# A change to a kernel

A Trainium2 kernel in Tile. Each change is traced through the code before it is run; then its result is given, and at the end why.

## The inputs

From the reference program:

~~~python
D_MODEL = 2048
BATCH = 1
SEQ = 256
DEPTH = 1
GRID_W = 64
GM_GROUPS = 8
GM_HEAD = 128
GM_WIDTH = GM_GROUPS * GM_HEAD
CHUNK = 128
NA_HEADS = 16
NA_HEAD_DIM = 64
NA_WIDTH = NA_HEADS * NA_HEAD_DIM
NA_KR = 8
NA_KC = 16
N_BRANCH = 2
IN_COLS = 2 * GM_WIDTH + 3 * NA_WIDTH + N_BRANCH * D_MODEL
D_FF = 5504
CONV_W = 3
RMS_EPS = 1e-6
LN_EPS = 1e-5
NEG_INF = -1e30
kernel_name = "hybrid_gmlp_natten_convffn_encoder"
_drawn_inputs = setup_inputs
def setup_inputs(seed: int = 0) -> dict:
    key = jax.random.key(seed)
    ks = jax.random.split(key, 17)
    f32 = jnp.float32
    n = lambda k, s: jax.random.normal(k, s, f32)
    return {
        "x": n(ks[0], (BATCH, SEQ, D_MODEL)),
        "norm_mix": 1.0 + 0.1 * n(ks[1], (DEPTH, D_MODEL)),
        "w_in": n(ks[2], (DEPTH, D_MODEL, IN_COLS)) * D_MODEL ** -0.5,
        "gm_ln_g": 1.0 + 0.1 * n(ks[3], (DEPTH, GM_WIDTH)),
        "gm_ln_b": 0.01 * n(ks[4], (DEPTH, GM_WIDTH)),
        "gm_w_s": n(ks[5], (DEPTH, GM_GROUPS, CHUNK, CHUNK)) * CHUNK ** -0.5,
        "gm_b_s": 1.0 + 0.1 * n(ks[6], (DEPTH, GM_GROUPS, CHUNK)),
        "na_rpb": 0.5 * n(ks[7], (DEPTH, NA_HEADS, 2 * NA_KR - 1, 2 * NA_KC - 1)),
        "w_branch": n(ks[8], (DEPTH, GM_WIDTH + NA_WIDTH, D_MODEL)) * GM_WIDTH ** -0.5,
        "w_out": n(ks[9], (DEPTH, D_MODEL, D_MODEL)) * D_MODEL ** -0.5,
        "norm_ffn": 1.0 + 0.1 * n(ks[10], (DEPTH, D_MODEL)),
        "w_up": n(ks[11], (DEPTH, D_MODEL, 2 * D_FF)) * D_MODEL ** -0.5,
        "conv_k": n(ks[12], (DEPTH, CONV_W, 2 * D_FF)) * CONV_W ** -0.5,
        "conv_b": 0.01 * n(ks[13], (DEPTH, 2 * D_FF)),
        "w_down": n(ks[14], (DEPTH, D_FF, D_MODEL)) * D_FF ** -0.5,
        "norm_final": 1.0 + 0.1 * n(ks[15], (D_MODEL,)),
    }
def setup_inputs(seed=0):
    import zlib
    import numpy as np
    out = dict(_drawn_inputs(seed))
    spreads = {}
    factors = {'gm_ln_b': 8.0, 'conv_b': 8.0}
    for name, (base, spread) in spreads.items():
        noise = np.random.default_rng([zlib.crc32(name.encode()), seed]).standard_normal(out[name].shape)
        drawn = base * np.exp(spread * noise) if base else spread * noise
        out[name] = __import__('jax').numpy.asarray(drawn.astype(out[name].dtype))
    for name, factor in factors.items():
        out[name] = (out[name] * factor).astype(out[name].dtype)
    return out
~~~

## The kernel

This version passes the check below. Parts that the changes do not touch are left out, as marked.

~~~python
from contextlib import ExitStack
import concourse.bass as bass
import concourse.tile as tile
from concourse import mybir
from concourse._compat import with_exitstack
from concourse.masks import make_identity
F32 = mybir.dt.float32
F32R = mybir.dt.float32r
AF = mybir.ActivationFunctionType
OP = mybir.AluOpType
AX = mybir.AxisListType
PSUM = bass.MemoryType.PSUM
T = 256
D = 2048
NT = T // 128
KD = D // 128
GMW = 1024
GMG = 8
HEADS = 16
NAW = 1024
DFF = 5504
NF = DFF // 128
IN_COLS = 2 * GMW + 3 * NAW + 2 * D
U0, V0, Q0, K0, VA0, GA0, GB0 = 0, 1024, 2048, 3072, 4096, 5120, 7168
RPB_R, RPB_C = 15, 31
NEG = -1e30
ROWS = T // 64
NBLK = 4
WIN = 32
WIN0 = (0, 8, 24, 32)
UNION = 40
HPG = 4
RUN = (ROWS - 1) * RPB_C + WIN
RMS_EPS = 1e-6
LN_EPS = 1e-5
LOAD_AHEAD = 5
SPLIT_AHEAD = 3
WAKE = (9, 8)
@with_exitstack
def trunk_kernel(ctx, tc, x, norm_mix, w_in, ln_g, ln_b, w_s, b_s, rpb, w_branch, w_out,
                 norm_ffn, w_up, conv_k, conv_b, w_down, norm_final, out):
    nc = tc.nc
    ctx.enter_context(tc.manual_schedule())
    def pool(name, side="left", bufs=1, space=None):
        kw = {} if space is None else {"space": space}
        st = ExitStack()
        p = st.enter_context(tc.tile_pool(name=name, bufs=bufs, side=side, reuse_waits="tile", **kw))
        return p, st
    def keep(name, side="left", bufs=1, space=None):
        p, st = pool(name, side, bufs, space)
        ctx.push(st)
        return p
    psum = keep("psum", bufs=8, space=PSUM)
    const = keep("const")
    wpool = keep("weights")
    tmp = keep("tmp")
    hpool = keep("hT")
    ypool, y_st = pool("yT", "right")
    junk = tmp.tile([128, 512], F32, name="junk")
    def bank():
        return psum.tile([128, 512], F32, name="bank")
    pieces = []
    def plan(src, row0, nk, blocks):
        first = len(pieces)
        for k in range(0, nk, 2):
            pieces.append((src, row0 + k * 128, min(2, nk - k), blocks))
        return first
    raw, split_t = {}, {}
    n_loaded = [0]
    n_split = [0]
    first = {}
    def load_to(n):
        while n_loaded[0] < min(n, len(pieces)):
            i = n_loaded[0]
            n_loaded[0] += 1
            if i in preload:
                for f in preload[i]:
                    f()
            src, r0, kn, (c0, cn, nb, cs) = pieces[i]
            w = wpool.tile([128, 2, 512], F32, name="wraw", bufs=LOAD_AHEAD)
            ld = src.shape[-1]
            if i == 0:
                for k in range(kn):
                    if k:
                        load_x(256, 256)
                    nc.sync.dma_start(w[:, k, :cn], src[r0 + k * 128:r0 + (k + 1) * 128, c0:c0 + cn])
            elif nb == 1:
                nc.sync.dma_start(
                    w[:, :kn, :cn],
                    bass.AP(tensor=src.tensor, offset=src.offset + r0 * ld + c0,
                            ap=[[ld, 128], [128 * ld, kn], [1, cn]]))
            else:
                for b in range(nb):
                    nc.sync.dma_start(
                        w[:, :kn, b * cn:(b + 1) * cn],
                        bass.AP(tensor=src.tensor, offset=src.offset + r0 * ld + c0 + b * cs,
                                ap=[[ld, 128], [128 * ld, kn], [1, cn]]))
            raw[i] = w
    def split_to(n):
        while n_split[0] < min(n, len(pieces)):
            i = n_split[0]
            n_split[0] += 1
            src, r0, kn, (c0, cn, nb, cs) = pieces[i]
            w = raw.pop(i)
            h = wpool.tile([128, 2, 512], F32R, name="whi", bufs=SPLIT_AHEAD + 1)
            l = wpool.tile([128, 2, 512], F32R, name="wlo", bufs=SPLIT_AHEAD + 1)
            m = cn * nb
            def part(k):
                nc.scalar.activation(h[:, k, :m], w[:, k, :m], AF.Copy)
                nc.vector.tensor_sub(l[:, k, :m], w[:, k, :m], h[:, k, :m].bitcast(F32))
            if i:
                part(slice(0, kn))
            else:
                part(slice(0, 1))
                first["rest"] = lambda: part(slice(1, 2))
            split_t[i] = (h, l)
    tasks = {}
    preload = {}
    def at(i, f):
        tasks.setdefault(i, []).append(f)
    cur = [0]
    midway = {}
    def run_tasks(i):
        while tasks.get(i):
            tasks[i].pop(0)()
    def begin(i):
        cur[0] = i
        load_to(i + LOAD_AHEAD)
        if i == 0:
            gm_turn()
            split_to(1)
        if i < 5:
            run_tasks(i)
            split_to(i + 2 if i < 4 else i + SPLIT_AHEAD + 1)
        else:
            split_to(i + SPLIT_AHEAD + 1)
            run_tasks(i)
    def natural(src, row0, nk, c0, cn, acts, done):
        n0 = plan(src, row0, nk, (c0, cn, 1, 0))
        return ("nat", n0, nk, cn, acts, done)
    def stationary(src, row0, nk, c0, cn, nb, cs, acts, done):
        n0 = plan(src, row0, nk, (c0, cn, nb, cs))
        return ("ws", n0, nk, cn * nb, acts, done)
    def spread_products(g, ps, i, h, l):
        kind, n0, nk, m, acts, done = g
        k0 = 2 * (i - n0)
        def high(k):
            for b, p in enumerate(ps):
                nc.tensor.matmul(p, h[:, k - k0, b * 128:(b + 1) * 128], acts(k), start=k == 0, stop=k == nk - 1)
        def low(k):
            for b, p in enumerate(ps):
                nc.tensor.matmul(p[:, :T], l[:, k - k0, b * 128:(b + 1) * 128], acts(k)[:, 0, :],
                                 start=False, stop=False)
        for k in range(k0, min(k0 + 2, nk)):
            for f in (high, low) if k < nk - 1 else (low, high):
                f(k)
    def products(g, ps, i, b, h, l):
        kind, n0, nk, m, acts, done = g
        k0 = 2 * (i - n0)
        for kk in range(min(2, nk - k0)):
            k = k0 + kk
            a = acts(k)
            st, sp = k == 0, k == nk - 1
            p = ps[b][:, :m]
            xh = a[:, 0, b * 128:(b + 1) * 128]
            xl = a[:, 1, b * 128:(b + 1) * 128]
            nc.tensor.matmul(p, xh, h[:, kk, :m], start=st, stop=False)
            nc.tensor.matmul(p, xl, h[:, kk, :m], start=False, stop=False)
            nc.tensor.matmul(p, xh, l[:, kk, :m], start=False, stop=sp)
    def run_group(g, by_block=0):
        kind, n0, nk, m, acts, done = g
        nblk = NT if kind == "nat" else m // 128
        n1 = n0 + (nk + 1) // 2
        ps = None
        for i in range(n0, n1 - by_block):
            begin(i)
            h, l = split_t.pop(i)
            if ps is None:
                ps = [bank() for _ in range(nblk)]
            if kind == "ws":
                spread_products(g, ps, i, h, l)
                continue
            for b in range(nblk):
                if b == 1 and i in midway:
                    midway.pop(i)()
                products(g, ps, i, b, h, l)
        if not by_block:
            done(ps, n1)
            return
        for b in range(nblk):
            for i in range(n1 - by_block, n1):
                if b == 0:
                    begin(i)
                products(g, ps, i, b, *split_t[i])
            done(ps, b)
    def finish_tasks():
        i = cur[0] + 1
        while any(tasks.values()):
            run_tasks(i)
            i += 1
    ident = const.tile([128, 128], F32)
    make_identity(nc, ident)
    xin, xin_st = pool("xin")
    xs = xin.tile([128, NT, D], F32)
    def load_x(c0, n):
        nc.sync.dma_start(xs[:, :, c0:c0 + n],
                          bass.AP(tensor=x.tensor, offset=x.offset + c0, ap=[[D, 128], [128 * D, NT], [1, n]]))
    def rows(src, off, n):
        return bass.AP(tensor=src.tensor, offset=src.offset + off, ap=[[128, n], [1, 128]])
    def vec_T(name, src, off, n, dst, queue=None):
        t = xin.tile([n, 128], F32, name=name)
        def load():
            (queue or nc.sync).dma_start(t, rows(src, off, n))
        def go():
            p = bank()
            nc.tensor.transpose(p[:, :n], t, ident[:n, :n])
            nc.vector.tensor_copy(dst, p[:, :n])
        return load, go
    gmix = const.tile([128, KD], F32)
    gffn = const.tile([128, KD], F32)
    ck = const.tile([128, 4, 2 * NF], F32)
    gm_load, gm_turn = vec_T("gm_rows", norm_mix, 0, KD, gmix, nc.scalar)
    gm_load()
    ws_raw = xin.tile([128, GMG, 128], F32)
    def load_ws():
        nc.sync.dma_start(ws_raw, bass.AP(tensor=w_s.tensor, offset=w_s.offset,
                                          ap=[[128, 128], [128 * 128, GMG], [1, 128]]))
    one = const.tile([128, 1], F32)
    nc.vector.memset(one, 1.0)
    def sqrt_ready():
        nc.scalar.activation(one, one, AF.Sqrt)
    sqrt_ready()
    wake = bank()
    def keep_awake(n):
        for _ in range(n):
            nc.tensor.transpose(wake[:, :128], ident, ident)
    keep_awake(WAKE[0])
    late = [vec_T("gf_rows", norm_ffn, 0, KD, gffn)]
    for j in range(3):
        late.append(vec_T(f"ck_rows{j}", conv_k, j * 2 * DFF, 2 * NF, ck[:, j, :]))
    late.append(vec_T("cb_rows", conv_b, 0, 2 * NF, ck[:, 3, :]))
    def rstd(name, ssum, n, eps):
        w = ssum.shape[-1]
        a = const.tile([128, w], F32, name=name + "_a")
        r = const.tile([128, w], F32, name=name + "_r")
        s = const.tile([128, w], F32, name=name + "_s")
        nc.vector.tensor_scalar(a, ssum, 1.0 / n, float(eps), op0=OP.mult, op1=OP.add)
        nc.scalar.activation(s, a, AF.Sqrt)
        nc.vector.reciprocal(r, s)
        nc.vector.tensor_mul(s, r, r)
        nc.vector.tensor_mul(s, s, a)
        nc.vector.tensor_scalar(s, s, -0.5, 1.5, op0=OP.mult, op1=OP.add)
        nc.vector.tensor_mul(r, r, s)
        return r
    def bcast_cols(name, r):
        rb = const.tile([128, T], F32, name=name)
        p = bank()
        for t in range(NT):
            nc.tensor.matmul(p[:, t * 128:(t + 1) * 128], r[:, t:t + 1].to_broadcast([128, 128]), ident,
                             start=True, stop=True)
        nc.scalar.activation(rb, p[:, :T], AF.Copy)
        return rb
    def split_pair(p, dsts, gs):
        for kk in range(2):
            nc.scalar.activation(dsts[kk][:, 0, :], p[:, kk * T:(kk + 1) * T], AF.Copy,
                                 scale=1.0 if gs is None else gs[:, kk:kk + 1])
        for kk in range(2):
            hi, lo, v = dsts[kk][:, 0, :].bitcast(F32), dsts[kk][:, 1, :], p[:, kk * T:(kk + 1) * T]
            if gs is None:
                nc.vector.tensor_sub(lo, v, hi)
            else:
                nc.vector.scalar_tensor_tensor(lo, v, gs[:, kk:kk + 1], hi, op0=OP.mult, op1=OP.subtract)
    def split_plain(p, dst):
        nc.scalar.activation(dst[:, 0, :], p, AF.Copy)
        nc.vector.tensor_sub(dst[:, 1, :], p, dst[:, 0, :].bitcast(F32))
    xT = [hpool.tile([128, 2, T], F32R, name=f"h{k}") for k in range(KD)]
    def x_chunk(c):
        p = bank()
        for kk in range(2):
            k = c * 2 + kk
            for t in range(NT):
                nc.tensor.transpose(p[:, kk * T + t * 128:kk * T + (t + 1) * 128],
                                    xs[:, t, k * 128:(k + 1) * 128], ident)
        split_pair(p, xT[2 * c:2 * c + 2], gmix[:, 2 * c:2 * c + 2])
    yT = [ypool.tile([128, 2, T], F32R, name=f"y{k}") for k in range(KD)]
    groups = []
    st1 = {}
    gm_pool = {}
    def ev_vg(j):
        def done(ps, i):
            if j == 0:
                at(i + 2, lambda: gelu_v(ps, i))
            else:
                gelu_v(ps, i)
        def gelu_v(ps, i):
            G = gm_pool["p"]
            if j == 0:
                gm_pool["v"] = [G.tile([128, GMW], F32, name=f"vg{t}") for t in range(NT)]
                gm_pool["sum"] = const.tile([128, NT, 2], F32, name="vsum")
            for t in range(NT):
                nc.scalar.activation(gm_pool["v"][t][:, j * 512:(j + 1) * 512], ps[t], AF.Gelu_apprx_tanh,
                                     scale=st1["r"][:, t:t + 1], accum_out=gm_pool["sum"][:, t, j:j + 1])
            if j == 1:
                at(i + 1, ln_stats)
        return done
    def ln_stats():
        i = cur[0]
        mu = const.tile([128, NT], F32, name="mu")
        nm = const.tile([128, NT], F32, name="nmu")
        s2 = const.tile([128, NT], F32, name="vs2")
        s4 = const.tile([128, NT, 2], F32, name="vs4")
        nr = const.tile([128, NT], F32, name="nmr")
# ... lines 313 to 316 left out
        def squares(t):
            for c in range(2):
                nc.scalar.activation(junk, gm_pool["v"][t][:, c * 512:(c + 1) * 512], AF.Square,
                                     bias=nm[:, t:t + 1], accum_out=s4[:, t, c:c + 1])
        def scale():
            nc.vector.tensor_add(s2, s4[:, :, 0], s4[:, :, 1])
            box["r"] = rstd("ln", s2, GMW, LN_EPS)
            nc.vector.tensor_mul(nr, nm, box["r"])
        def normal(t):
            v = gm_pool["v"][t]
            nc.scalar.activation(v, v, AF.Identity, scale=box["r"][:, t:t + 1], bias=nr[:, t:t + 1])
        def affine(t):
            v = gm_pool["v"][t]
            nc.vector.tensor_mul(v, v, gm_pool["g"])
            nc.vector.tensor_add(v, v, gm_pool["b"])
# ... lines 332 to 337 left out
    def ev_u(j):
        def done(ps, i):
            G = gm_pool["p"]
            if j == 0:
                gm_pool["u"] = [G.tile([128, T], F32, name=f"u{b}") for b in range(8)]
            us = combine(ps)
            for b in range(4):
                nc.vector.tensor_mul(us[b], us[b], st1["rb"])
            def act():
                for b in range(4):
                    nc.scalar.activation(gm_pool["u"][j * 4 + b], us[b], AF.Gelu_apprx_tanh)
            at(i + 1, act)
            for b in range(4):
                at(i + 3 + b, lambda g=j * 4 + b: mix(g))
        return done
    def combine(ps):
        outs = []
        bs = []
        for p in ps:
            t = tmp.tile([128, T], F32, name="tb", bufs=3)
            nc.scalar.activation(t, p[:, T:], AF.Copy)
            a = tmp.tile([128, T], F32, name="ta", bufs=6)
# ... lines 360 to 362 left out
    def mix(g):
# ... lines 364 to 367 left out
        y = gm_pool["p"].tile([128, T], F32, name="ya", bufs=1)
# ... lines 369 to 373 left out
    def ev_va(j):
        def done(ps, i):
            A = at_pool["p"]
            va = A.tile([128, NT, 512], F32, name="va", bufs=1)
            for t in range(NT):
                nc.scalar.activation(va[:, t, :], ps[t], AF.Copy, scale=st1["r"][:, t:t + 1])
            def windows(r):
                for b in range(NBLK):
                    c0 = (r % 2) * 64 + WIN0[b]
                    nc.gpsimd.dma_start(at_pool["v"][r * WIN:(r + 1) * WIN, b, j * 512:(j + 1) * 512],
                                        va[c0:c0 + WIN, r // 2, :])
            for r in range(ROWS):
                at(i + 1 + r // 2, lambda r=r: windows(r))
        return done
    def in_blocks(t):
        return t.rearrange("p (r b c) -> p b c r", r=ROWS, b=NBLK)[:, :, ::-1, ::-1]
    def packed(t):
        return t.rearrange("p (b c r) -> p b c r", b=NBLK, r=ROWS)
    def ev_qk(j):
        def done(ps, i):
            a = combine(ps)
            rows_of = (slice(0, 64), slice(64, 128))
            def spread(b):
                A = at_pool["p"]
                q, k, hp = a[b], a[2 + b], 2 * j + b
                KL = at_pool["kl"]
                nc.vector.tensor_mul(q, q, st1["rb"])
                nc.vector.tensor_mul(k, k, st1["rb"])
                Q, K = [], []
                for s in range(2):
                    own, oth = rows_of[s], rows_of[1 - s]
                    qs = A.tile([128, T], F32R, name=f"qs{s}")
                    ks = A.tile([128, T], F32R, name=f"ks{s}")
                    nc.scalar.activation(packed(qs[own]), in_blocks(q[own]), AF.Copy)
                    nc.scalar.activation(ks[own], k[own], AF.Copy)
                    nc.scalar.activation(ks[oth], k[own], AF.Copy)
                    nc.vector.tensor_sub(packed(qs[oth]), in_blocks(q[own]), packed(qs[own]).bitcast(F32))
                    nc.vector.tensor_sub(KL[s][own], k[own], ks[own].bitcast(F32))
                    Q.append(qs)
                    K.append(ks)
                at_pool["qk", hp] = (Q, K, KL)
            for b in range(2):
                at(i + 7 * b, lambda b=b: spread(b))
                attend(2 * j + b, i + 3 + 7 * b)
        return done
    def bias_start(i, g):
        A = at_pool["p"]
        runs = []
        def load(b, r):
            t, half = divmod(b, 2)
            if b % 2 == 0 and r == 0:
                runs.append(A.tile([128, HPG, 128], F32, name=f"run{t}"))
            nc.gpsimd.dma_start(
                runs[t][half * 64 + r:half * 64 + 64:ROWS, :, :RUN],
                bass.AP(tensor=rpb.tensor,
                        offset=rpb.offset + (g * HPG * RPB_R + ROWS + r) * RPB_C + WIN0[b] - 16 * b,
                        ap=[[1, 16], [RPB_R * RPB_C, HPG], [1, RUN]]))
        def keep_window(b):
# ... lines 432 to 437 left out
            if b == NBLK - 1:
                sides = sides[::-1]
            def select(dst, src, n, side):
                sign, base, k0, k1 = side
                nc.gpsimd.affine_select(out=dst[:, :, k0:k1], in_=src[:, :, k0:k1] if src is dst else src,
# ... lines 443 to 451 left out
        def mask(t):
            if t == 0:
                at_pool["bias", g] = A.tile([128, NT, HPG, 128], F32, name="bias")
            for b in (2 * t, 2 * t + 1):
                keep_window(b)
# ... lines 457 to 460 left out
    def attend(hp, i):
        A = at_pool["p"]
        box = {}
        def scores():
            Q, K, KL = at_pool.pop(("qk", hp))
# ... lines 466 to 473 left out
            sc = A.tile([128, 2, NT, 128], F32, name="sc", bufs=2)
# ... lines 475 to 483 left out
            mx = const.tile([128, 2, NT], F32, name="mx", bufs=2)
            sm = const.tile([128, 2, NT], F32, name="sm", bufs=2)
# ... lines 486 to 496 left out
        def weigh():
            sc, sm = box["p"], box["sm"]
            for s in range(2):
                for t in range(NT):
                    nc.vector.tensor_scalar(sc[:, s, t, :], sc[:, s, t, :], sm[:, s, t:t + 1], None, op0=OP.mult)
        def turn():
            sc = box["p"]
            pT = A.tile([128, 2, NT, 128], F32, name="pT", bufs=1)
# ... lines 505 to 529 left out
    mg = {}
    def ev_gate(br, j):
        def done(ps, i):
            g = mg["p"].tile([128, NT, 512], F32, name=f"g{br}", bufs=2)
            for t in range(NT):
                nc.scalar.activation(g[:, t, :], ps[t], AF.Sigmoid, scale=st1["r"][:, t:t + 1])
            mg[br, j] = g
        return done
    def ev_branch(br, j):
        def done(ps, i):
            g = mg[br, j]
            for t in range(NT):
                nc.vector.tensor_mul(g[:, t, :], ps[t], g[:, t, :])
            if br == 1:
                for t in range(NT):
                    nc.vector.tensor_add(g[:, t, :], g[:, t, :], mg[0, j][:, t, :])
                at(i + 2, lambda: turn_m(j))
        return done
    def turn_m(j):
        if j == 0:
            mg["mp"], mg["m_st"] = pool("mT", "left")
            mg["mT"] = [mg["mp"].tile([128, 2, T], F32R, name=f"m{k}") for k in range(KD)]
# ... lines 552 to 561 left out
    rs = {}
    def load_xr(j):
        xr = rs["p"].tile([128, NT, 512], F32, name="xr", bufs=2)
        nc.gpsimd.dma_start(xr, bass.AP(tensor=x.tensor, offset=x.offset + j * 512,
                                        ap=[[D, 128], [128 * D, NT], [1, 512]]))
        rs["xr", j] = xr
    def ev_out(j):
        def done(ps, i):
            x2, xr = rs["x2"], rs["xr", j]
            for t in range(NT):
                nc.vector.tensor_add(x2[:, t, j * 512:(j + 1) * 512], ps[t], xr[:, t, :])
            if j < 2:
                load_xr(j + 2)
            at(i + 2, lambda: turn_x2(j))
            for t in range(NT):
                nc.scalar.activation(junk, x2[:, t, j * 512:(j + 1) * 512], AF.Square,
                                     accum_out=rs["ss"][:, t, j:j + 1])
            if j == 3:
                at(i + 2, norm2)
        return done
    def norm2():
        s = const.tile([128, NT], F32, name="ss2")
        nc.vector.tensor_reduce(s, rs["ss"], axis=AX.X, op=OP.add)
        r = rstd("n2", s, D, RMS_EPS)
        at(cur[0] + 3, lambda: rs.__setitem__("rb", bcast_cols("rb2", r)))
    def turn_x2(j):
        x2 = rs["x2"]
        for k2 in range(2):
# ... lines 590 to 596 left out
            for kk in range(2):
                rs["h", k + kk] = hpool.tile([128, 2, T], F32R, name=f"h{k + kk}")
            split_pair(p, (rs["h", k], rs["h", k + 1]), gffn[:, k:k + 2])
    ff = {}
    def ev_up(f0, nb):
        def done(ps, i):
            n = nb
            a = []
            for p in ps:
                t = tmp.tile([128, T], F32, name="tb", bufs=3)
                nc.scalar.activation(t, p[:, T:], AF.Copy)
                u = tmp.tile([128, T], F32, name="ta", bufs=6)
                nc.vector.tensor_add(u, p[:, :T], t)
                a.append(u)
            def conv(b):
                c = []
                for u, ch in ((a[b], f0 + b), (a[n + b], NF + f0 + b)):
                    nc.vector.tensor_mul(u, u, rs["rb"])
                    v = ff["p"].tile([128, T], F32, name="tc", bufs=4)
                    nc.scalar.activation(v, u, AF.Identity, scale=ck[:, 1, ch:ch + 1], bias=ck[:, 3, ch:ch + 1])
                    c.append((u, v, ch))
                for u, v, ch in c:
                    nc.vector.scalar_tensor_tensor(v[:, 1:], u[:, :T - 1], ck[:, 0, ch:ch + 1], v[:, 1:],
                                                   op0=OP.mult, op1=OP.add)
                    nc.vector.scalar_tensor_tensor(v[:, :T - 1], u[:, 1:], ck[:, 2, ch:ch + 1], v[:, :T - 1],
                                                   op0=OP.mult, op1=OP.add)
                at(cur[0] + 1, lambda: gate(b, c[0][1], c[1][1]))
            def gate(b, g, v):
                nc.scalar.activation(g, g, AF.Silu)
                nc.vector.tensor_mul(g, g, v)
                at(cur[0] + 1, lambda: split_plain(g, ff["a"][f0 + b]))
            at(i + 1, lambda: conv(0))
            if n > 1:
                at(i + (5 if f0 + 3 == NF else 3), lambda: conv(1))
        return done
    fin = {}
    def add_down(ps, t, j):
        x2 = rs["x2"]
        c = slice(j * 512, (j + 1) * 512)
        nc.vector.tensor_add(x2[:, t, c], ps[t], x2[:, t, c])
        nc.scalar.activation(junk, x2[:, t, c], AF.Square, accum_out=fin["ss"][:, t, j:j + 1])
    def ev_down(j):
        def done(ps, i):
            for t in range(NT):
                add_down(ps, t, j)
            x2 = rs["x2"]
            for t in range(NT):
                c = slice(j * 512, (j + 1) * 512)
                nc.vector.tensor_mul(x2[:, t, c], x2[:, t, c], fin["g", j])
            if j < 2:
                fin["load"]()
        return done
    def finish_start():
        fin["part"] = const.tile([128, NT], F32, name="part")
        nc.vector.tensor_reduce(fin["part"], fin["ss"][:, :, 0:3], axis=AX.X, op=OP.add)
        nc.vector.tensor_scalar(fin["part"], fin["part"], 1.0 / D, RMS_EPS, op0=OP.mult, op1=OP.add)
    def finish(ps, t):
# ... lines 654 to 656 left out
        y = hpool.tile([128, 512], F32, name=f"h{t}")
        nc.vector.tensor_mul(y, x2[:, t, last], fin["g", 3])
        a, r, q, e = (const.tile([128, 1], F32, name=f"{n}3{t}") for n in "arqe")
        nc.vector.tensor_scalar(a, fin["ss"][:, t, 3:4], 1.0 / D, fin["part"][:, t:t + 1], op0=OP.mult, op1=OP.add)
        nc.scalar.activation(q, a, AF.Sqrt)
        nc.vector.reciprocal(r, q)
        nc.vector.scalar_tensor_tensor(e, r, r, a, op0=OP.mult, op1=OP.mult)
        nc.vector.tensor_scalar(e, e, -0.5, 1.5, op0=OP.mult, op1=OP.add)
        both = const.tile([128, 1], F32, name=f"b3{t}")
        for n, (c0, c1) in enumerate(((0, 256), (256, 768), (768, 1280), (1280, 1536), (1536, 2048))):
            v = x2[:, t, c0:c1]
            u = y if c1 == D else v
            if n == 2:
                nc.scalar.activation(v, u, AF.Copy, scale=both)
            else:
                nc.vector.tensor_scalar(v, u, r, e, op0=OP.mult, op1=OP.mult)
            if n == 0:
                nc.vector.tensor_mul(both, r, e)
        for n, (c0, c1) in enumerate(((0, 256), (256, 768), (1280, 1536), (768, 1280), (1536, 2048))):
            (nc.scalar if n == 3 else nc.sync).dma_start(out[0, t * 128:(t + 1) * 128, c0:c1], x2[:, t, c0:c1])
    w_in2 = w_in[0]
    w_br, w_o, w_u, w_d = w_branch[0], w_out[0], w_up[0], w_down[0]
    xt = lambda k: xT[k]
    g_vg = [natural(w_in2, 0, KD, V0 + j * 512, 512, xt, ev_vg(j)) for j in range(2)]
    g_u = [stationary(w_in2, 0, KD, U0 + j * 512, 512, 1, 0, xt, ev_u(j)) for j in range(2)]
    def g_va(j):
        return natural(w_in2, 0, KD, VA0 + j * 512, 512, xt, ev_va(j))
    def g_qk(j):
        return stationary(w_in2, 0, KD, Q0 + j * 256, 256, 2, K0 - Q0, xt, ev_qk(j))
    def g_gate(br, j):
        return natural(w_in2, 0, KD, (GA0, GB0)[br] + j * 512, 512, xt, ev_gate(br, j))
    def g_branch(br, j):
        return natural(w_br, br * 1024, 8, j * 512, 512, lambda k: yT[br * 8 + k], ev_branch(br, j))
# ... lines 690 to 694 left out
    g_o = [natural(w_o, 0, KD, j * 512, 512, lambda k: mg["mT"][k], ev_out(j)) for j in range(4)]
    g_up = []
    for f in range(0, NF, 2):
        nb = min(2, NF - f)
        g_up.append(stationary(w_u, 0, KD, f * 128, nb * 128, 2, DFF, lambda k: rs["h", k], ev_up(f, nb)))
    g_dn = [natural(w_d, 0, NF, j * 512, 512, lambda k: ff["a"][k], ev_down(j) if j < 3 else finish) for j in range(4)]
    preload[0] = [lambda: load_x(0, 256)]
    for c in range(2, 8):
        preload[c] = [lambda c=c: load_x(256 * c, 256)]
    at(0, lambda: x_chunk(0))
    at(0, lambda: first["rest"]())
    at(0, lambda: keep_awake(WAKE[1]))
    midway[0] = lambda: x_chunk(1)
    for c in range(2, 8):
        at(c - 1, lambda c=c: x_chunk(c))
    xsq = const.tile([128, NT, 4], F32)
    def x_stats(c):
        for t in range(NT):
            nc.scalar.activation(junk, xs[:, t, c * 512:(c + 1) * 512], AF.Square, accum_out=xsq[:, t, c:c + 1])
    def x_norm():
        s = const.tile([128, NT], F32, name="ss1")
        nc.vector.tensor_reduce(s, xsq, axis=AX.X, op=OP.add)
        r = rstd("n1", s, D, RMS_EPS)
        st1["r"] = r
    for c in range(4):
        at(5 + c, lambda c=c: x_stats(c))
    at(9, x_norm)
    at(12, lambda: st1.__setitem__("rb", bcast_cols("rb1", st1["r"])))
    G, G_st = pool("gmlp", "right")
    gm_pool["p"] = G
    gm_pool["wsT"] = G.tile([128, GMG, 128], F32, name="wsT")
    gm_pool["g"] = G.tile([128, GMW], F32, name="lng")
    gm_pool["b"] = G.tile([128, GMW], F32, name="lnb")
    gm_pool["bs"] = G.tile([128, GMG, 128], F32, name="bsb")
    preload[9] = [load_ws]
    for n, (dst, src) in enumerate(((gm_pool["g"], ln_g), (gm_pool["b"], ln_b),
                                    (gm_pool["bs"].rearrange("p a b -> p (a b)"), b_s))):
        preload[10 + n] = [lambda dst=dst, src=src: nc.sync.dma_start(
            dst, bass.AP(tensor=src.tensor, offset=src.offset, ap=[[0, 128], [1, GMW]]))]
    def turn_ws(h):
        p = bank()
        for g in range(4):
            nc.tensor.transpose(p[:, g * 128:(g + 1) * 128], ws_raw[:, h * 4 + g, :], ident)
        nc.vector.tensor_copy(gm_pool["wsT"][:, h * 4:h * 4 + 4, :].rearrange("p a b -> p (a b)"), p)
    at(14, lambda: turn_ws(0))
    at(15, lambda: turn_ws(1))
    preload[13] = [ld for ld, _ in late]
    for n, (_, f) in enumerate(late):
        at(17 + n // 2, f)
    for g in g_vg:
        run_group(g)
    run_group(g_u[0])
    xin_st.close()
    A, A_st = pool("attn")
    at_pool["p"] = A
    at_pool["kl"] = [A.tile([128, T], F32R, name=f"kl{s}") for s in range(2)]
    for s in range(2):
        nc.gpsimd.memset(at_pool["kl"][s][(1 - s) * 64:(2 - s) * 64].bitcast(F32), 0.0)
    at_pool["v"] = A.tile([128, NBLK, NAW], F32, name="vw")
    bias_start(g_u[1][1] + 2, 0)
    run_group(g_u[1])
    run_group(g_at[0])
    G_st.close()
    mg["p"], mg_st = pool("merge", "right")
    for g in g_at[1:]:
        run_group(g)
# ... lines 761 to 765 left out
    rs["ss"] = const.tile([128, NT, 4], F32, name="ss_2")
    def open_x2():
# ... lines 768 to 771 left out
        rs["x2"] = xp.tile([128, NT, D], F32, name="x2")
# ... lines 773 to 782 left out
    ff["a"] = [fa.tile([128, 2, T], F32R, name=f"a{k}") for k in range(NF)]
    fc = {}
    def open_conv():
        ff["p"], fc["st"] = pool("conv", "right")
# ... lines 787 to 789 left out
    def open_fin():
        fc["st"].close()
        fin["p"], fin_st = pool("fin", "right")
        ctx.push(fin_st)
        for _ in range(2):
            load_fin()
    fin["ss"] = const.tile([128, NT, 4], F32, name="ss_3")
    at(g_dn[0][1] + 6, open_fin)
    def load_fin():
        j = fin["next"] = fin.get("next", -1) + 1
        fin["g", j] = fin["p"].tile([128, 512], F32, name="gfin", bufs=2)
        nc.gpsimd.dma_start(fin["g", j], bass.AP(tensor=norm_final.tensor, offset=norm_final.offset + j * 512,
                                                 ap=[[0, 128], [1, 512]]))
    fin["load"] = load_fin
    at(g_dn[3][1], sqrt_ready)
    at(g_dn[3][1] + 2, finish_start)
    for g in g_dn[:3]:
        run_group(g)
    run_group(g_dn[3], SPLIT_AHEAD + 1)
    finish_tasks()
_INS = ['x', 'norm_mix', 'w_in', 'gm_ln_g', 'gm_ln_b', 'gm_w_s', 'gm_b_s', 'na_rpb', 'w_branch', 'w_out',
        'norm_ffn', 'w_up', 'conv_k', 'conv_b', 'w_down', 'norm_final']
_OUTS = [((1, 256, 2048), 'float32')]
def kernel(**inputs):
    import numpy as _np
    import concourse.bacc as _bacc
    import concourse.tile as _tile
    from concourse import mybir as _mybir
    from concourse.bass_utils import run_bass_kernel_spmd as _run
    nc = _bacc.Bacc("TRN2", target_bir_lowering=False, num_devices=1)
    arrays, args = {}, []
    for name in _INS:
        a = _np.ascontiguousarray(inputs[name])
        arrays[f"in_{name}_dram"] = a
        args.append(nc.dram_tensor(f"in_{name}_dram", a.shape, _mybir.dt.from_np(a.dtype), kind="ExternalInput").ap())
    for i, (shape, dtype) in enumerate(_OUTS):
        dt = _mybir.dt.from_np(_np.dtype(dtype))
        args.append(nc.dram_tensor(f"out_{i}_dram", shape, dt, kind="ExternalOutput").ap())
    with _tile.TileContext(nc) as tc:
        trunk_kernel(tc, *args)
    r = _run(nc, [arrays], core_ids=[0])
    got = tuple(r.results[0][f"out_{i}_dram"] for i in range(len(_OUTS)))
    return got[0]
~~~

## The check

Each version is built for the chip and then run in the instruction-level simulator with its race detector on. The run must end, and the outputs must be finite and agree with the reference within bounds. A version can fail by a data race, a semaphore race, a deadlock, NaN or inf, wrong values, a read of memory that it has not written, or a refusal by the build. The simulator fills memory that was never written with NaN and refuses most reads of bytes that still belong to an earlier tile. Tile gives a tile its slot at its first write; tiles of one tag take their slots in the order in which the code first writes them, while other ready work may be reordered; a deadlock over slots is found when the kernel is built. The race detector takes semaphore waits and drains, with what follows from them, as order. Queue order serves between TensorE's matmuls and transposes, except in the row-tile case below; on another engine it does not order a compute instruction's write after an earlier compute instruction's read, whatever the distance. It also counts as data races, when nothing orders them, two engines on one PSUM bank and 32-partition quadrant, reads included; two matmuls from different row tiles of one tiling mode into one bank and quadrant; and two Pool instructions in which different Q7 cores both read or both write the same 16 partitions, the cores being counted from each operand's start partition. A wait on an engine's compute instruction covers its earlier compute instructions. Most reads of SBUF or PSUM bytes last written under another tensor's name are refused, padding included.

## Change 1, to the kernel above

~~~diff
--- before.py
+++ after.py
@@ -33,12 +33,74 @@
 RUN = (ROWS - 1) * RPB_C + WIN
 RMS_EPS = 1e-6
 LN_EPS = 1e-5
+BLOCK = 1024
 LOAD_AHEAD = 5
 SPLIT_AHEAD = 3
 WAKE = (9, 8)
+def weight_groups():
+    g = []
+    def add(key, w, row0, nk, *blocks):
+        g.append((key, w, row0, nk, blocks))
+    def gate(br, j):
+        add(("gate", br, j), "w_in", 0, KD, ((GA0, GB0)[br] + j * 512, 512))
+    def branch(br, j):
+        add(("branch", br, j), "w_branch", br * 1024, 8, (j * 512, 512))
+    def qk(j):
+        add(("qk", j), "w_in", 0, KD, (Q0 + j * 256, 256), (K0 + j * 256, 256))
+    for j in range(2):
+        add(("vg", j), "w_in", 0, KD, (V0 + j * 512, 512))
+    for j in range(2):
+        add(("u", j), "w_in", 0, KD, (U0 + j * 512, 512))
+    for j in range(2):
+        add(("va", j), "w_in", 0, KD, (VA0 + j * 512, 512))
+        qk(j)
+    gate(0, 0)
+    qk(2)
+    gate(1, 0)
+    qk(3)
+    gate(0, 1)
+    gate(1, 1)
+    for j in range(2):
+        branch(0, j)
+        branch(1, j)
+    for j in (2, 3):
+        gate(0, j)
+        gate(1, j)
+        branch(0, j)
+        branch(1, j)
+    for j in range(4):
+        add(("out", j), "w_out", 0, KD, (j * 512, 512))
+    for f in range(0, NF, 2):
+        nb = min(2, NF - f) * 128
+        add(("up", f), "w_up", 0, KD, (f * 128, nb), (DFF + f * 128, nb))
+    for j in range(4):
+        add(("down", j), "w_down", 0, NF, (j * 512, 512))
+    return g
+def weight_pieces():
+    out, starts, at = [], {}, 0
+    for key, w, row0, nk, blocks in weight_groups():
+        starts[key] = len(out)
+        cols = sum(n for _, n in blocks)
+        per = max(1, BLOCK // cols) if BLOCK % cols == 0 and cols > 256 else 2
+        for k in range(0, nk, per):
+            kn = min(per, nk - k)
+            out.append((w, row0 + k * 128, kn, blocks, at, kn * cols))
+            at += 128 * kn * cols
+    return out, starts, at
+def packed_weights(arrays):
+    import numpy as np
+    pieces, _, total = weight_pieces()
+    flat = np.empty(total, np.float32)
+    for w, r0, kn, blocks, at, n in pieces:
+        rows = arrays[w][0, r0:r0 + kn * 128].reshape(kn, 128, -1)
+        d = flat[at:at + 128 * n].reshape(128, kn, -1)
+        c = 0
+        for c0, cn in blocks:
+            d[:, :, c:c + cn] = rows[:, :, c0:c0 + cn].transpose(1, 0, 2)
+            c += cn
+    return flat
 @with_exitstack
-def trunk_kernel(ctx, tc, x, norm_mix, w_in, ln_g, ln_b, w_s, b_s, rpb, w_branch, w_out,
-                 norm_ffn, w_up, conv_k, conv_b, w_down, norm_final, out):
+def trunk_kernel(ctx, tc, x, x_turned, weights, vectors, ln_g, ln_b, w_s_turned, b_s, rpb, norm_final, out):
     nc = tc.nc
     ctx.enter_context(tc.manual_schedule())
     def pool(name, side="left", bufs=1, space=None):
@@ -59,12 +121,8 @@
     junk = tmp.tile([128, 512], F32, name="junk")
     def bank():
         return psum.tile([128, 512], F32, name="bank")
-    pieces = []
-    def plan(src, row0, nk, blocks):
-        first = len(pieces)
-        for k in range(0, nk, 2):
-            pieces.append((src, row0 + k * 128, min(2, nk - k), blocks))
-        return first
+    pieces, starts, _ = weight_pieces()
+    counts = {key: nk for key, _, _, nk, _ in weight_groups()}
     raw, split_t = {}, {}
     n_loaded = [0]
     n_split = [0]
@@ -76,35 +134,27 @@
             if i in preload:
                 for f in preload[i]:
                     f()
-            src, r0, kn, (c0, cn, nb, cs) = pieces[i]
+            _, _, kn, _, off, n = pieces[i]
             w = wpool.tile([128, 2, 512], F32, name="wraw", bufs=LOAD_AHEAD)
-            ld = src.shape[-1]
-            if i == 0:
-                for k in range(kn):
-                    if k:
-                        load_x(256, 256)
-                    nc.sync.dma_start(w[:, k, :cn], src[r0 + k * 128:r0 + (k + 1) * 128, c0:c0 + cn])
-            elif nb == 1:
-                nc.sync.dma_start(
-                    w[:, :kn, :cn],
-                    bass.AP(tensor=src.tensor, offset=src.offset + r0 * ld + c0,
-                            ap=[[ld, 128], [128 * ld, kn], [1, cn]]))
-            else:
-                for b in range(nb):
-                    nc.sync.dma_start(
-                        w[:, :kn, b * cn:(b + 1) * cn],
-                        bass.AP(tensor=src.tensor, offset=src.offset + r0 * ld + c0 + b * cs,
-                                ap=[[ld, 128], [128 * ld, kn], [1, cn]]))
+            cn = n // kn
+            parts = range(kn) if i == 0 else [slice(0, kn)]
+            for k in parts:
+                k0, k1 = (k, k + 1) if i == 0 else (0, kn)
+                if i == 0 and k:
+                    load_x(1)
+                src = bass.AP(tensor=weights.tensor, offset=weights.offset + off + k0 * cn,
+                              ap=[[n, 128], [cn, k1 - k0], [1, cn]])
+                nc.sync.dma_start(w[:, k0:k1, :cn], src)
             raw[i] = w
     def split_to(n):
         while n_split[0] < min(n, len(pieces)):
             i = n_split[0]
             n_split[0] += 1
-            src, r0, kn, (c0, cn, nb, cs) = pieces[i]
+            _, _, kn, _, _, n = pieces[i]
             w = raw.pop(i)
             h = wpool.tile([128, 2, 512], F32R, name="whi", bufs=SPLIT_AHEAD + 1)
             l = wpool.tile([128, 2, 512], F32R, name="wlo", bufs=SPLIT_AHEAD + 1)
-            m = cn * nb
+            m = n // kn
             def part(k):
                 nc.scalar.activation(h[:, k, :m], w[:, k, :m], AF.Copy)
                 nc.vector.tensor_sub(l[:, k, :m], w[:, k, :m], h[:, k, :m].bitcast(F32))
@@ -119,7 +169,6 @@
     def at(i, f):
         tasks.setdefault(i, []).append(f)
     cur = [0]
-    midway = {}
     def run_tasks(i):
         while tasks.get(i):
             tasks[i].pop(0)()
@@ -127,7 +176,6 @@
         cur[0] = i
         load_to(i + LOAD_AHEAD)
         if i == 0:
-            gm_turn()
             split_to(1)
         if i < 5:
             run_tasks(i)
@@ -135,24 +183,21 @@
         else:
             split_to(i + SPLIT_AHEAD + 1)
             run_tasks(i)
-    def natural(src, row0, nk, c0, cn, acts, done):
-        n0 = plan(src, row0, nk, (c0, cn, 1, 0))
-        return ("nat", n0, nk, cn, acts, done)
-    def stationary(src, row0, nk, c0, cn, nb, cs, acts, done):
-        n0 = plan(src, row0, nk, (c0, cn, nb, cs))
-        return ("ws", n0, nk, cn * nb, acts, done)
+    def group(kind, key, acts, done):
+        n = pieces[starts[key]]
+        return (kind, starts[key], counts[key], n[5] // n[2], acts, done)
     def spread_products(g, ps, i, h, l):
         kind, n0, nk, m, acts, done = g
         k0 = 2 * (i - n0)
         def high(k):
             for b, p in enumerate(ps):
-                nc.tensor.matmul(p, h[:, k - k0, b * 128:(b + 1) * 128], acts(k), start=k == 0, stop=k == nk - 1)
+                nc.tensor.matmul(p, h[:, k - k0, b * 128:(b + 1) * 128], acts(k), start=k == 0, stop=k == nk - 2)
         def low(k):
             for b, p in enumerate(ps):
                 nc.tensor.matmul(p[:, :T], l[:, k - k0, b * 128:(b + 1) * 128], acts(k)[:, 0, :],
-                                 start=False, stop=False)
-        for k in range(k0, min(k0 + 2, nk)):
-            for f in (high, low) if k < nk - 1 else (low, high):
+                                 start=False, stop=k == nk - 1)
+        for f in (high, low) if (i - n0) % 2 == 0 else (low, high):
+            for k in range(k0, min(k0 + 2, nk)):
                 f(k)
     def products(g, ps, i, b, h, l):
         kind, n0, nk, m, acts, done = g
@@ -181,8 +226,6 @@
                 spread_products(g, ps, i, h, l)
                 continue
             for b in range(nblk):
-                if b == 1 and i in midway:
-                    midway.pop(i)()
                 products(g, ps, i, b, h, l)
         if not by_block:
             done(ps, n1)
@@ -202,29 +245,15 @@
     make_identity(nc, ident)
     xin, xin_st = pool("xin")
     xs = xin.tile([128, NT, D], F32)
-    def load_x(c0, n):
-        nc.sync.dma_start(xs[:, :, c0:c0 + n],
-                          bass.AP(tensor=x.tensor, offset=x.offset + c0, ap=[[D, 128], [128 * D, NT], [1, n]]))
-    def rows(src, off, n):
-        return bass.AP(tensor=src.tensor, offset=src.offset + off, ap=[[128, n], [1, 128]])
-    def vec_T(name, src, off, n, dst, queue=None):
-        t = xin.tile([n, 128], F32, name=name)
-        def load():
-            (queue or nc.sync).dma_start(t, rows(src, off, n))
-        def go():
-            p = bank()
-            nc.tensor.transpose(p[:, :n], t, ident[:n, :n])
-            nc.vector.tensor_copy(dst, p[:, :n])
-        return load, go
-    gmix = const.tile([128, KD], F32)
-    gffn = const.tile([128, KD], F32)
-    ck = const.tile([128, 4, 2 * NF], F32)
-    gm_load, gm_turn = vec_T("gm_rows", norm_mix, 0, KD, gmix, nc.scalar)
-    gm_load()
-    ws_raw = xin.tile([128, GMG, 128], F32)
-    def load_ws():
-        nc.sync.dma_start(ws_raw, bass.AP(tensor=w_s.tensor, offset=w_s.offset,
-                                          ap=[[128, 128], [128 * 128, GMG], [1, 128]]))
+    xk = xin.tile([128, KD, T], F32)
+    def load_x(k0, n=1):
+        nc.sync.dma_start(xk[:, k0:k0 + n, :], x_turned[:, k0:k0 + n, :])
+    def load_rows(t):
+        nc.sync.dma_start(xs[:, t, :], x[0, t * 128:(t + 1) * 128, :])
+    vec = const.tile([128, 2 * KD + 8 * NF], F32)
+    gmix, gffn = vec[:, :KD], vec[:, KD:2 * KD]
+    ck = vec[:, 2 * KD:].rearrange("p (j f) -> p j f", j=4)
+    nc.scalar.dma_start(gmix, vectors[:, :KD])
     one = const.tile([128, 1], F32)
     nc.vector.memset(one, 1.0)
     def sqrt_ready():
@@ -235,10 +264,6 @@
         for _ in range(n):
             nc.tensor.transpose(wake[:, :128], ident, ident)
     keep_awake(WAKE[0])
-    late = [vec_T("gf_rows", norm_ffn, 0, KD, gffn)]
-    for j in range(3):
-        late.append(vec_T(f"ck_rows{j}", conv_k, j * 2 * DFF, 2 * NF, ck[:, j, :]))
-    late.append(vec_T("cb_rows", conv_b, 0, 2 * NF, ck[:, 3, :]))
     def rstd(name, ssum, n, eps):
         w = ssum.shape[-1]
         a = const.tile([128, w], F32, name=name + "_a")
@@ -260,11 +285,11 @@
                              start=True, stop=True)
         nc.scalar.activation(rb, p[:, :T], AF.Copy)
         return rb
-    def split_pair(p, dsts, gs):
-        for kk in range(2):
+    def split_pair(p, dsts, gs, part=(0, 1)):
+        for kk in part:
             nc.scalar.activation(dsts[kk][:, 0, :], p[:, kk * T:(kk + 1) * T], AF.Copy,
                                  scale=1.0 if gs is None else gs[:, kk:kk + 1])
-        for kk in range(2):
+        for kk in part:
             hi, lo, v = dsts[kk][:, 0, :].bitcast(F32), dsts[kk][:, 1, :], p[:, kk * T:(kk + 1) * T]
             if gs is None:
                 nc.vector.tensor_sub(lo, v, hi)
@@ -274,14 +299,9 @@
         nc.scalar.activation(dst[:, 0, :], p, AF.Copy)
         nc.vector.tensor_sub(dst[:, 1, :], p, dst[:, 0, :].bitcast(F32))
     xT = [hpool.tile([128, 2, T], F32R, name=f"h{k}") for k in range(KD)]
-    def x_chunk(c):
-        p = bank()
-        for kk in range(2):
-            k = c * 2 + kk
-            for t in range(NT):
-                nc.tensor.transpose(p[:, kk * T + t * 128:kk * T + (t + 1) * 128],
-                                    xs[:, t, k * 128:(k + 1) * 128], ident)
-        split_pair(p, xT[2 * c:2 * c + 2], gmix[:, 2 * c:2 * c + 2])
+    def x_chunk(c, part=(0, 1)):
+        split_pair(xk[:, 2 * c:2 * c + 2, :].rearrange("p k t -> p (k t)"), xT[2 * c:2 * c + 2],
+                   gmix[:, 2 * c:2 * c + 2], part)
     yT = [ypool.tile([128, 2, T], F32R, name=f"y{k}") for k in range(KD)]
     groups = []
     st1 = {}
@@ -289,7 +309,7 @@
     def ev_vg(j):
         def done(ps, i):
             if j == 0:
-                at(i + 2, lambda: gelu_v(ps, i))
+                at(i + 6, lambda: gelu_v(ps, i))
             else:
                 gelu_v(ps, i)
         def gelu_v(ps, i):
@@ -674,39 +694,37 @@
                 nc.vector.tensor_mul(both, r, e)
         for n, (c0, c1) in enumerate(((0, 256), (256, 768), (1280, 1536), (768, 1280), (1536, 2048))):
             (nc.scalar if n == 3 else nc.sync).dma_start(out[0, t * 128:(t + 1) * 128, c0:c1], x2[:, t, c0:c1])
-    w_in2 = w_in[0]
-    w_br, w_o, w_u, w_d = w_branch[0], w_out[0], w_up[0], w_down[0]
     xt = lambda k: xT[k]
-    g_vg = [natural(w_in2, 0, KD, V0 + j * 512, 512, xt, ev_vg(j)) for j in range(2)]
-    g_u = [stationary(w_in2, 0, KD, U0 + j * 512, 512, 1, 0, xt, ev_u(j)) for j in range(2)]
+    g_vg = [group("nat", ("vg", j), xt, ev_vg(j)) for j in range(2)]
+    g_u = [group("ws", ("u", j), xt, ev_u(j)) for j in range(2)]
     def g_va(j):
-        return natural(w_in2, 0, KD, VA0 + j * 512, 512, xt, ev_va(j))
+        return group("nat", ("va", j), xt, ev_va(j))
     def g_qk(j):
-        return stationary(w_in2, 0, KD, Q0 + j * 256, 256, 2, K0 - Q0, xt, ev_qk(j))
+        return group("ws", ("qk", j), xt, ev_qk(j))
     def g_gate(br, j):
-        return natural(w_in2, 0, KD, (GA0, GB0)[br] + j * 512, 512, xt, ev_gate(br, j))
+        return group("nat", ("gate", br, j), xt, ev_gate(br, j))
     def g_branch(br, j):
-        return natural(w_br, br * 1024, 8, j * 512, 512, lambda k: yT[br * 8 + k], ev_branch(br, j))
+        return group("nat", ("branch", br, j), lambda k: yT[br * 8 + k], ev_branch(br, j))
     g_at = [g_va(0), g_qk(0), g_va(1), g_qk(1), g_gate(0, 0), g_qk(2), g_gate(1, 0), g_qk(3), g_gate(0, 1),
             g_gate(1, 1), g_branch(0, 0)]
     g_m = [g_branch(1, 0), g_branch(0, 1), g_branch(1, 1)]
     for j in (2, 3):
         g_m += [g_gate(0, j), g_gate(1, j), g_branch(0, j), g_branch(1, j)]
-    g_o = [natural(w_o, 0, KD, j * 512, 512, lambda k: mg["mT"][k], ev_out(j)) for j in range(4)]
-    g_up = []
-    for f in range(0, NF, 2):
-        nb = min(2, NF - f)
-        g_up.append(stationary(w_u, 0, KD, f * 128, nb * 128, 2, DFF, lambda k: rs["h", k], ev_up(f, nb)))
-    g_dn = [natural(w_d, 0, NF, j * 512, 512, lambda k: ff["a"][k], ev_down(j) if j < 3 else finish) for j in range(4)]
-    preload[0] = [lambda: load_x(0, 256)]
-    for c in range(2, 8):
-        preload[c] = [lambda c=c: load_x(256 * c, 256)]
-    at(0, lambda: x_chunk(0))
+    g_o = [group("nat", ("out", j), lambda k: mg["mT"][k], ev_out(j)) for j in range(4)]
+    g_up = [group("ws", ("up", f), lambda k: rs["h", k], ev_up(f, min(2, NF - f))) for f in range(0, NF, 2)]
+    g_dn = [group("nat", ("down", j), lambda k: ff["a"][k], ev_down(j) if j < 3 else finish) for j in range(4)]
+    preload[0] = [lambda: load_x(0)]
+    for c in range(1, 8):
+        preload[c] = [lambda c=c: load_x(2 * c, 2)]
+    at(0, lambda: x_chunk(0, (0,)))
     at(0, lambda: first["rest"]())
+    at(0, lambda: x_chunk(0, (1,)))
     at(0, lambda: keep_awake(WAKE[1]))
-    midway[0] = lambda: x_chunk(1)
+    at(0, lambda: x_chunk(1))
     for c in range(2, 8):
         at(c - 1, lambda c=c: x_chunk(c))
+    for t in range(NT):
+        preload[10 + t] = [lambda t=t: load_rows(t)]
     xsq = const.tile([128, NT, 4], F32)
     def x_stats(c):
         for t in range(NT):
@@ -717,30 +735,21 @@
         r = rstd("n1", s, D, RMS_EPS)
         st1["r"] = r
     for c in range(4):
-        at(5 + c, lambda c=c: x_stats(c))
-    at(9, x_norm)
-    at(12, lambda: st1.__setitem__("rb", bcast_cols("rb1", st1["r"])))
+        at(9 + c, lambda c=c: x_stats(c))
+    at(13, x_norm)
+    at(15, lambda: st1.__setitem__("rb", bcast_cols("rb1", st1["r"])))
     G, G_st = pool("gmlp", "right")
     gm_pool["p"] = G
     gm_pool["wsT"] = G.tile([128, GMG, 128], F32, name="wsT")
     gm_pool["g"] = G.tile([128, GMW], F32, name="lng")
     gm_pool["b"] = G.tile([128, GMW], F32, name="lnb")
     gm_pool["bs"] = G.tile([128, GMG, 128], F32, name="bsb")
-    preload[9] = [load_ws]
+    preload[12] = [lambda: nc.sync.dma_start(gm_pool["wsT"], w_s_turned)]
+    preload[16] = [lambda: nc.sync.dma_start(vec[:, KD:], vectors[:, KD:])]
     for n, (dst, src) in enumerate(((gm_pool["g"], ln_g), (gm_pool["b"], ln_b),
                                     (gm_pool["bs"].rearrange("p a b -> p (a b)"), b_s))):
-        preload[10 + n] = [lambda dst=dst, src=src: nc.sync.dma_start(
+        preload[13 + n] = [lambda dst=dst, src=src: nc.sync.dma_start(
             dst, bass.AP(tensor=src.tensor, offset=src.offset, ap=[[0, 128], [1, GMW]]))]
-    def turn_ws(h):
-        p = bank()
-        for g in range(4):
-            nc.tensor.transpose(p[:, g * 128:(g + 1) * 128], ws_raw[:, h * 4 + g, :], ident)
-        nc.vector.tensor_copy(gm_pool["wsT"][:, h * 4:h * 4 + 4, :].rearrange("p a b -> p (a b)"), p)
-    at(14, lambda: turn_ws(0))
-    at(15, lambda: turn_ws(1))
-    preload[13] = [ld for ld, _ in late]
-    for n, (_, f) in enumerate(late):
-        at(17 + n // 2, f)
     for g in g_vg:
         run_group(g)
     run_group(g_u[0])
@@ -807,8 +816,6 @@
         run_group(g)
     run_group(g_dn[3], SPLIT_AHEAD + 1)
     finish_tasks()
-_INS = ['x', 'norm_mix', 'w_in', 'gm_ln_g', 'gm_ln_b', 'gm_w_s', 'gm_b_s', 'na_rpb', 'w_branch', 'w_out',
-        'norm_ffn', 'w_up', 'conv_k', 'conv_b', 'w_down', 'norm_final']
 _OUTS = [((1, 256, 2048), 'float32')]
 def kernel(**inputs):
     import numpy as _np
@@ -816,12 +823,27 @@
     import concourse.tile as _tile
     from concourse import mybir as _mybir
     from concourse.bass_utils import run_bass_kernel_spmd as _run
+    a = {name: _np.asarray(v) for name, v in inputs.items()}
+    vectors = _np.concatenate([a["norm_mix"][0].reshape(KD, 128), a["norm_ffn"][0].reshape(KD, 128),
+                               a["conv_k"][0].reshape(3 * 2 * NF, 128), a["conv_b"][0].reshape(2 * NF, 128)])
+    laid_out = {
+        "x": a["x"],
+        "x_turned": a["x"][0].T.reshape(KD, 128, T).transpose(1, 0, 2),
+        "weights": packed_weights(a),
+        "vectors": vectors.T,
+        "ln_g": a["gm_ln_g"],
+        "ln_b": a["gm_ln_b"],
+        "w_s_turned": a["gm_w_s"][0].transpose(2, 0, 1),
+        "b_s": a["gm_b_s"],
+        "rpb": a["na_rpb"],
+        "norm_final": a["norm_final"],
+    }
     nc = _bacc.Bacc("TRN2", target_bir_lowering=False, num_devices=1)
     arrays, args = {}, []
-    for name in _INS:
-        a = _np.ascontiguousarray(inputs[name])
-        arrays[f"in_{name}_dram"] = a
-        args.append(nc.dram_tensor(f"in_{name}_dram", a.shape, _mybir.dt.from_np(a.dtype), kind="ExternalInput").ap())
+    for name, v in laid_out.items():
+        v = _np.ascontiguousarray(v)
+        arrays[f"in_{name}_dram"] = v
+        args.append(nc.dram_tensor(f"in_{name}_dram", v.shape, _mybir.dt.from_np(v.dtype), kind="ExternalInput").ap())
     for i, (shape, dtype) in enumerate(_OUTS):
         dt = _mybir.dt.from_np(_np.dtype(dtype))
         args.append(nc.dram_tensor(f"out_{i}_dram", shape, dt, kind="ExternalOutput").ap())
~~~

### Trace

1. Hunks in diff order.
 - `BLOCK`, `weight_groups`, `weight_pieces`, `packed_weights`: host-side lists and one flat float32 array of weights.
 - Signature: `x_turned`, `weights`, `vectors` and `w_s_turned` replace the raw weights and vectors.
 - `load_to`/`split_to`: `wraw` is filled from `weights` with stride `n` per partition; `m = n // kn`.
 - `midway` and `gm_turn` go; `group` replaces `natural`/`stationary`.
 - `spread_products`: new matmul order and new `stop` flags on the four stationary banks.
 - `xk` [128,16,256] in `xin`; `load_x`, `load_rows`; one tile `vec` with views `gmix`, `gffn`, `ck`; the `vec_T` tiles and `ws_raw` go.
 - `split_pair` gets `part`; `x_chunk` reads `xk` in SBUF instead of a bank.
 - `gelu_v` for j=0 moves from i+2 to i+6; x statistics move to 9..12, `x_norm` to 13, `rb1` to 15; `wsT` and the vectors arrive by DMA at new preloads.
 - Host: `laid_out` builds ten inputs.

2. Does the piece order equal the order in which groups run? The old `plan` calls ran vg, u, then `g_at`, `g_m`, `g_o`, `g_up`, `g_dn`. `weight_groups` gives vg 0,1; u 0,1; va0, qk0, va1, qk1, gate00, qk2, gate10, qk3, gate01, gate11; branch 00, 10, 01, 11; then for j=2,3 gate, gate, branch, branch; out, up, down. `g_at` ends in `g_branch(0, 0)` and `g_m` begins `g_branch(1, 0), g_branch(0, 1), g_branch(1, 1)`. The same sequence.

3. Does `per` ever differ from 2? For cols 512, 1024//512 = 2. The last `up` group has f=42, nb=128, so cols 256, and `cols > 256` is false: 2. So `k0 = 2 * (i - n0)` stays right. Down has nk=43: 22 pieces, the last with kn=1; `n1 = n0 + (nk + 1) // 2` agrees. `n[5] // n[2]` is 512 or 256.

4. Bytes of a weight piece. Host: `flat[at:at + 128 * n].reshape(128, kn, -1)`, a view, so element (p,k,c) is at + p*n + k*cols + c. Device: `ap=[[n, 128], [cn, k1 - k0], [1, cn]]` with offset `off + k0 * cn`. For piece 0, n=1024, cn=512; k=1 starts at 512. For a middle qk piece the columns are 256 of Q then 256 of K, which is what `a[b], a[2 + b]` expects. The last down piece has n=512 and kn=1, writing `w[:, 0:1, :512]`. All bytes read later in `part` (`:m`, `:kn` or single k) are written. The array has 2048*9216 + 2*2048*2048 + 2048*11008 + 5504*2048 elements, the sum of the five matrices, so nothing is out of bounds.

5. x in turned form. `x[0].T.reshape(16,128,256).transpose(1,0,2)` puts feature k*128+p at [p,k,:]. `preload[0]` loads k=0, `load_x(1)` inside piece 0 loads k=1, `preload[c]` loads 2c and 2c+1 for c=1..7. `begin(0)` calls `load_to(5)`, so k=0..9 are issued; `x_chunk(c)` runs at c-1, its load issued at begin(max(0,c-4)). Piece i needs xT[2i], xT[2i+1]; `x_chunk(1)` runs at task 0, `x_chunk(7)` at 6, before piece 7. `first["rest"]` is set in `split_to(1)`, which precedes `run_tasks(0)`. Each read follows its writer.

6. Operand legality in `x_chunk`. The `rearrange("p k t -> p (k t)")` covers 512 contiguous elements. ScalarE reads SBUF with a [128,1] scale. VectorE's `scalar_tensor_tensor(lo, v, gs, hi)` now has two SBUF tensor inputs, all starting at partition 0, so the different-quadrant hang described by the Trainium skill's VectorE page does not arise.

7. `vec` has 32 + 344 = 376 columns. Host rows: 16 + 16 + 258 + 86 = 376, turned to [128,376]. `ck` splits into j=4 of 86: three conv taps and the bias, the old order. `gmix` is written by the ScalarE queue at the start, the remainder by `preload[16]` at begin(12); `gffn` is first read during the out groups and `ck` after them. The two DMAs write disjoint columns.

8. `xs` now serves only statistics. `load_rows(0)` and `load_rows(1)` are issued with pieces 10 and 11, at begin(6) and begin(7). `x_stats(0)` is task 9. `x_norm` is 13 and sets `st1["r"]`. Is `gelu_v` of j=0 still later? Its `done` gets i=8, so it is task 14; 14 > 13. j=1 evaluates with i=16 after piece 15. `rb1` at 15 precedes u's `done` at 24. The preloads 10..16 have no shared key, so none is overwritten.

9. `wsT`: formerly a transpose of `ws_raw[:, g, :]`, giving [c,g,p]; the host `transpose(2, 0, 1)` gives the same. It is issued at begin(8), the ln vectors and `b_s` at begin(9..11). `ln_stats` comes at 17 and `mix` at 27 or later. Their bodies are partly left out, but the names they read are written.

10. PSUM slots. vg0 holds two banks until 14. Live meanwhile: vg0 two, vg1 two (`wake` was last written at task 0): four of eight. `rb1` adds one, after vg0 was read. u0 asks for four at piece 16, when both gelus have been issued. Removing the x, vector and w_s transposes only frees banks. No cycle appears: each awaited release has its reader issued earlier.

11. Space: `xin` is now 16 + 16 = 32 KiB. Once it closes, `attn` takes its place with `gmlp` still open: vw 16, va 4, kl 2, qs/ks 4, sc 4, pT 2, run 4, bias 4 = 40 KiB on printed lines alone. That already fitted, and `vec` equals the three old tiles, so 32 KiB fits.

12. `spread_products`, nk=16. Piece 0: high(0) with start on all four banks, high(1), low(0), low(1). Each bank's first matmul is the full 512-column one with `start`, so later ones add. Middle piece 3 (odd): low(6), low(7), high(6), high(7). Last piece 7: low(14), low(15), high(14), high(15). Every product occurs once.

13. Where does `stop` fall? low(15) carries stop on `p[:, :T]`, high(14) carries stop on 512 columns, and high(15), the real last matmul, has start and stop False. Does that lose a sum? The Trainium skill's PSUM page states that the last flag behaves as 0x0 and has no observable effect; the bits stay set until another `first_mm`. So high(15) adds to set bits and the numbers are right. Is the evacuation ordered after high(15)? Tile's dependencies follow accesses, not the flag: the reads in `combine` and `ev_up` depend on all writers. What remains is a check on group state: low(15) already carries a stop, while high(14) and high(15) continue the group after it. The Trainium skill does not say that this is refused.

14. Host names: `laid_out` order equals the signature, `out` last. `load_xr` still uses `x` in its old layout, `norm_final` stays, `g_u[1][1]` and `g_dn[0][1]` are still start indices. Lines around the out phase are left out and not judged.

15. Weighing: no printed line yields a race, an unwritten read or wrong data. The riskiest new access is `x_chunk` reading `xk`, closed by the preload order in `load_to`; the riskiest form is the misplaced `stop`, where the flag having no effect on accumulation settles the numbers but not a check on group state. The forecast is a pass, with the residual doubt on `stop`.

Verdict before the run: it passes the check (chance of passing: 77 in 100).

### Result

The version deadlocked.

~~~text
DeadlockException: Deadlock detected!
Tile whi_1118 (needed by I-1120, InstActivation from kernel.py::159) is waiting for a slot of tag 'whi' (without tag= or offset=, a tile's tag is its name) of pool 'weights' (bufs=4); all of that tag's slots are held by whi_1102, whi_1106, whi_1110, whi_1114.
Tile wraw_169 (needed by I-170, InstDMACopy from kernel.py::147) is waiting for a slot of tag 'wraw' (without tag= or offset=, a tile's tag is its name) of pool 'weights' (bufs=5); all of that tag's slots are held by wraw_156, wraw_159, wraw_162, wraw_165, wraw_167.
If the tiles on a line above must be live at the same time, raise bufs= for their tag or give some of them another tag.
  line 850, in kernel: with _tile.TileContext(nc) as tc:
~~~

## Why change 1 failed

Another version passed the same check. Against the failing version:

~~~diff
--- before.py
+++ after.py
@@ -134,27 +134,27 @@
             if i in preload:
                 for f in preload[i]:
                     f()
-            _, _, kn, _, off, n = pieces[i]
+            _, _, kn, _, off, size = pieces[i]
             w = wpool.tile([128, 2, 512], F32, name="wraw", bufs=LOAD_AHEAD)
-            cn = n // kn
+            cn = size // kn
             parts = range(kn) if i == 0 else [slice(0, kn)]
             for k in parts:
                 k0, k1 = (k, k + 1) if i == 0 else (0, kn)
                 if i == 0 and k:
                     load_x(1)
                 src = bass.AP(tensor=weights.tensor, offset=weights.offset + off + k0 * cn,
-                              ap=[[n, 128], [cn, k1 - k0], [1, cn]])
+                              ap=[[size, 128], [cn, k1 - k0], [1, cn]])
                 nc.sync.dma_start(w[:, k0:k1, :cn], src)
             raw[i] = w
     def split_to(n):
         while n_split[0] < min(n, len(pieces)):
             i = n_split[0]
             n_split[0] += 1
-            _, _, kn, _, _, n = pieces[i]
+            _, _, kn, _, _, size = pieces[i]
             w = raw.pop(i)
             h = wpool.tile([128, 2, 512], F32R, name="whi", bufs=SPLIT_AHEAD + 1)
             l = wpool.tile([128, 2, 512], F32R, name="wlo", bufs=SPLIT_AHEAD + 1)
-            m = n // kn
+            m = size // kn
             def part(k):
                 nc.scalar.activation(h[:, k, :m], w[:, k, :m], AF.Copy)
                 nc.vector.tensor_sub(l[:, k, :m], w[:, k, :m], h[:, k, :m].bitcast(F32))
@@ -191,11 +191,11 @@
         k0 = 2 * (i - n0)
         def high(k):
             for b, p in enumerate(ps):
-                nc.tensor.matmul(p, h[:, k - k0, b * 128:(b + 1) * 128], acts(k), start=k == 0, stop=k == nk - 2)
+                nc.tensor.matmul(p, h[:, k - k0, b * 128:(b + 1) * 128], acts(k), start=k == 0, stop=k == nk - 1)
         def low(k):
             for b, p in enumerate(ps):
                 nc.tensor.matmul(p[:, :T], l[:, k - k0, b * 128:(b + 1) * 128], acts(k)[:, 0, :],
-                                 start=False, stop=k == nk - 1)
+                                 start=False, stop=False)
         for f in (high, low) if (i - n0) % 2 == 0 else (low, high):
             for k in range(k0, min(k0 + 2, nk)):
                 f(k)
~~~

The cause is name shadowing. In `load_to(n)`, `_, _, kn, _, off, n = pieces[i]` overwrites the bound that `while n_loaded[0] < min(n, len(pieces))` tests. `load_to(5)` sets n to 1024 after piece 0. Later sizes are 1024 or 512, and there are 144+32+32+176+88 = 472 pieces, so the first `begin(0)` traces every load. `split_to(1)` rebinds n in the same way and traces every split before `run_tasks(0)` and any product.

With `bufs=4`, the fifth split needs a `whi` slot held by the first four (whi_1102 to whi_1114). Those are freed by products traced later. The products need `x_chunk` activations, which stand behind the waiting I-1120 on ScalarE. The `wraw` line follows from the same wait. Counted in trace order (three numbers for a piece with one preload, two for pieces 8 and 9, which have none), wraw_156 to wraw_167 are pieces 4 to 8 and wraw_169 is piece 9, the tenth load. It needs the slot of piece 4, whose split is the waiting I-1120. The message names the waits; the chain between them is likely, read from the code under `manual_schedule`.

The deciding rule comes from the code (a Python local is rebound) and the message (all slots held). Renaming the field to `size` keeps the bound and cures the fault. The passing version also moves the `stop` flags back to the last matmul; the message does not concern them, and this pair of runs does not settle the doubt of step 13. The earlier passing kernel unpacked `src, r0, kn, (c0, cn, nb, cs)`, which left `n` alone.

On a chip. The build stops while the instructions are being ordered, so no program exists and nothing reaches a chip.

The trace in hindsight. Step 4 used `n=1024` as a piece size and step 5 said "`begin(0)` calls `load_to(5)`, so k=0..9 are issued", without seeing that both are one variable. The loop was assumed to stop at 5. Running its second trip, `min(1024, 472)`, would have shown it, and `split_to(1)` likewise.

Step 5's load schedule is therefore false, as are the begin numbers for loads in steps 7, 8 and 9: all preloads fire inside `begin(0)`. Step 5's "Each read follows its writer" and step 4's "All bytes read later in `part`" fail as well: `part`, `w`, `h`, `l` and `m` are locals that every trip of `split_to` rebinds, so `first["rest"]` would act on the last piece, which has kn=1 and no written second half, and the second half of piece 0 would never be split. Step 10 counted only PSUM banks and closed with "No cycle appears: each awaited release has its reader issued earlier"; for `whi` and `wraw` the readers come later. No step counted slots for those two tags, though their depths, `LOAD_AHEAD` = 5 and `SPLIT_AHEAD + 1` = 4, are printed. Step 15 names "the preload order in `load_to`" as what closes the riskiest access; that part still holds, since every `xk` load is traced inside `begin(0)` before any `x_chunk`.

To carry over. When a change alters a tuple unpacking inside a loop, check each newly bound name against the enclosing function's parameters and the loop condition, and run the second trip with the rebound value. Then compare the tiles traced ahead of their readers with each tag's `bufs`.
